# A change to a kernel

A Trainium2 kernel in raw Bass. Each change is traced through the code before it is run; then its result is given, and at the end why.

## The inputs

From the reference program:

~~~python
D_MODEL = 1024
BATCH = 1
SEQ = 512
DEPTH = 2
DEC_BATCH = 8
DEC_SEQ = 8
PAST_LEN = 4096
PAGE_SIZE = 128
HEAD_DIM = 64
H_A = 8
H_B = 8
H_C = D_MODEL // HEAD_DIM
D_A = H_A * HEAD_DIM
D_B = H_B * HEAD_DIM
D_C = H_C * HEAD_DIM
LORA_W = 64
LORA_A = 64
LORA_G = 128
RW_SPLITS = (D_A, 2 * D_A, 3 * D_A, 3 * D_A + LORA_W, 3 * D_A + LORA_W + LORA_A)
RW_COLS = 3 * D_A + LORA_W + LORA_A + LORA_G
FOX_COLS = 3 * D_B + H_B
EVEN_COLS = RW_COLS + FOX_COLS
ODD_COLS = 3 * D_C
D_FF = 4 * D_MODEL
DIL_PAIRS = ((128, 1), (512, 4), (2048, 16))
MAX_WINDOW = max(w for w, _ in DIL_PAIRS)
Q_BLOCK = 128
ROPE_THETA = 10000.0
NORM_EPS = 1e-6
LNX_EPS = 64e-5
ATTN_SCALE = HEAD_DIM ** -0.5
N_EVEN = (DEPTH + 1) // 2
N_ODD = DEPTH // 2
f32 = jnp.float32
kernel_name = "rwkv7_fox_dilated_hybrid_step"
~~~

The reference program's inputs, by name, type and shape:

~~~text
x_prompt: float32 [1, 512, 1024]
x_sample: float32 [8, 8, 1024]
cache_fox_k: float32 [1, 320, 128, 8, 64]
cache_fox_v: float32 [1, 320, 128, 8, 64]
cache_fox_logf: float32 [1, 320, 128, 8]
state_rwkv_wkv: float32 [1, 8, 8, 64, 64]
state_rwkv_shift: float32 [1, 8, 1792]
state_dil_k: float32 [1, 8, 2048, 16, 64]
state_dil_v: float32 [1, 8, 2048, 16, 64]
page_table: int32 [8, 32]
c_prompt: float32 [1, 1024]
c_sample: float32 [8, 1024]
ada_w: float32 [2, 2, 1024, 3072]
ada_b: float32 [2, 2, 3072]
norm_pre: float32 [2, 2, 1024]
norm_post: float32 [2, 2, 1024]
mlp_up: float32 [2, 1024, 4096]
mlp_down: float32 [2, 4096, 1024]
ev_w_in: float32 [1, 1024, 3336]
ev_w_out: float32 [1, 1024, 1024]
rw_mu: float32 [1, 1792]
rw_w0: float32 [1, 512]
rw_w2: float32 [1, 64, 512]
rw_a0: float32 [1, 512]
rw_a2: float32 [1, 64, 512]
rw_g2: float32 [1, 128, 512]
rw_k_k: float32 [1, 512]
rw_k_a: float32 [1, 512]
rw_r_k: float32 [1, 8, 64]
rw_lnx_w: float32 [1, 512]
rw_lnx_b: float32 [1, 512]
fox_b_f: float32 [1, 8]
od_w_in: float32 [1, 1024, 3072]
od_w_out: float32 [1, 1024, 1024]
~~~

## The kernel

This version passes the check below. Parts that the changes do not touch are left out, as marked.

~~~python
from contextlib import ExitStack
import numpy as np
import concourse.bass as bass
from concourse import mybir
P = 128
D = 1024
KC = D // P
NPR = 512
NSEQ, NNEW = 8, 8
NDEC = NSEQ * NNEW
TOK = NPR + NDEC
HALF = TOK // 2
NTILE = NPR // P
HD = 64
DA = 512
RWC, FXC, ODC = 14, 12, 24
RW_COLS = RWC * P
PAGES, PAGE = 32, 128
FF = 4096
DILT = 10
WIN = 2048
SCALE = HD ** -0.5
NEG = -1e30
NW = 4
# ... lines 25 to 30 stand in the diff
AX = mybir.AxisListType
RMAX = bass.bass_isa.ReduceOp.max
RADD = bass.bass_isa.ReduceOp.add
ds = bass.ds
def shape_constants():
    i = np.arange(P)
    a, b = i[:, None], i[None, :]
    one = lambda m: m.astype(np.float32)
    common = {
        "ident": one(a == b),
        "ones": np.ones((P, P), np.float32),
        "blockones": one(a // HD == b // HD),
# ... lines 43 to 53 left out
    seq, t = r // NNEW, r % NNEW
    later8 = np.zeros((P, NDEC))
    later8[:NDEC] = (seq[:, None] == seq[None, :]) & (t[:, None] > t[None, :])
    common["later8"] = later8
    own = np.zeros((P, NSEQ))
    own[:NDEC] = seq[:, None] == np.arange(NSEQ)[None, :]
    common["own"] = own
    mask_new = np.zeros((P, NDEC))
    mask_new[:NDEC] = np.where((seq[:, None] == seq[None, :]) & (t[:, None] <= t[None, :]), 0, NEG)
# ... lines 63 to 95 left out
    keys = dilated_keys()
# ... lines 97 to 114 left out
    def __init__(self, eng, sem, start=0):
        self.eng, self.sem, self.base, self.n = eng, sem, start, 0
# ... lines 117 to 124 left out
def build_trunk(nc, I, O):
# ... lines 126 to 128 left out
    def sem(name):
        count[0] += 1
        live.append(nc.alloc_semaphore(name=f"{name}_{count[0]}"))
        return live[-1]
# ... lines 133 to 145 left out
    def sb(scope, name, shape, dt=F32):
        count[0] += 1
        return scope.enter_context(nc.sbuf_tensor(f"{name}_{count[0]}", shape, dt))
    bank = [top.enter_context(nc.psum_tensor(f"bank{i}", [P, 512], F32)) for i in range(8)]
# ... lines 150 to 154 left out
    yT = sb(top, "yT", [P, KC, TOK])
    wring = [sb(top, f"wring{i}", [P, KC, P]) for i in range(NW)]
    cst = sb(top, "cst", [P, width(at_c)])
    C = {k: cst[:, o:o + n] for k, (o, n) in at_c.items()}
# ... lines 159 to 169 left out
    ident = C["ident"]
# ... lines 171 to 173 left out
    def wait_apart(eng, s, value):
        eng.wait_ge(s, value)
        eng.sem_inc(passed, 1)
    w_loaded = [sem(f"w_loaded{i}") for i in range(NW)]
    w_free = sem("w_free")
    def cols_of(w, first=0):
# ... lines 180 to 213 left out
    def load_and_turn():
        with ExitStack() as sc:
# ... lines 216 to 222 left out
            turned, vec_out, x_out, sig_ok, silu_ok, sct_ok = (sem(n) for n in ("turned", "vec_out", "x_out", "sig_ok", "silu_ok", "sct_ok"))
# ... lines 224 to 322 left out
    def rms_of(src):
        sq_even, sq_odd, sum_ok, std_ok, rstd_ok = (sem(n) for n in ("sq_even", "sq_odd", "sum_ok", "std_ok", "rstd_ok"))
# ... lines 325 to 334 left out
                    last = nc.tensor.matmul(bank[h][:, 0:HALF], C["ones"], hT[:, k, h * HALF:(h + 1) * HALF], start=(k == 0), stop=(k == KC - 1))
# ... lines 336 to 373 left out
    def add_to_stream(sub):
        on_act, on_pe, on_dve, rstd_ok = rms_of(yT)
        dstep, pstep, normed = sem("res_dve"), sem("res_pool"), sem("normed")
        G = 24 * sub + 16
        own = {"dve": (0, 1, 2, 3, 4), "pool": (5, 6, 7)}
# ... lines 379 to 477 left out
    def turn_rows(jobs, extra=None):
        turned, a_out, d_out = sem("row_turned"), sem("row_a"), sem("row_d")
        groups = []
        for src, c0, n, rows in jobs:
# ... lines 482 to 484 left out
        with nc.Block() as block:
# ... lines 486 to 504 left out
            def _(dve):
                for g, (src, c0, q, t, rows) in enumerate(groups):
                    if g % 2 == 1:
                        m = P if t < NTILE else NDEC
                        dve.wait_ge(turned, g + 1)
# ... lines 510 to 514 left out
    def store(eng, dst, src):
        n_stored[0] += 1
        eng.dma_start(dst, src).then_inc(stored, 16)
    def all_stored(eng):
        eng.wait_ge(stored, 16 * n_stored[0])
    def store_rows(rows, prompt_out, sample_out, wait=True):
# ... lines 521 to 525 left out
    def attend_prompt(npairs, qT, kT, vrows, chunk0, bias_mms):
        with ExitStack() as sc:
# ... lines 528 to 533 left out
            copied, score_ok, max_ok, exp_ok, inv_ok, norm_ok, pt_ok, ptc_ok, o_ok, oc_ok = (
                sem(n) for n in ("copied", "score_ok", "max_ok", "exp_ok", "inv_ok", "norm_ok", "pt_ok", "ptc_ok", "o_ok", "oc_ok"))
# ... lines 536 to 538 left out
            with nc.Block() as block:
                @block.gpsimd
                def _(pool):
                    pool.sem_inc(oc_ok, 0) if False else None
                @block.tensor
                def _(pe):
                    with pe.Fori(0, loops) as i:
                        def scores(u):
                            s, hp, qt = units[u]
# ... lines 548 to 550 left out
                            if u >= 4:
                                pe.wait_ge(exp_ok, i * NU + (u - 3))
# ... lines 553 to 555 left out
                            bias_mms(pe, b, i * 4 + 2 * s + hp, qt, n).then_inc(score_ok, 1)
                        def turn(u):
                            s, hp, qt = units[u]
                            pe.wait_ge(norm_ok, i * NU + u + 1)
                            if u >= 2:
                                pe.wait_ge(ptc_ok, i * NU + (u - 1))
                            for kt in range(qt + 1):
                                last = nc.tensor.transpose(bank[4 + u % 2][:, kt * P:(kt + 1) * P], prob[u % 3][:, kt * P:(kt + 1) * P], ident)
                            last.then_inc(pt_ok, 1)
                        def values(u):
                            s, hp, qt = units[u]
                            pe.wait_ge(ptc_ok, i * NU + u + 1)
                            if u >= 2:
                                pe.wait_ge(oc_ok, i * NU + (u - 1))
                            for kt in range(qt + 1):
                                last = nc.tensor.matmul(bank[6 + u % 2][64 * hp:64 * hp + 64, 0:P], VP[s][:, kt, 64 * hp:64 * hp + 64],
                                                        probT[u % 2][:, kt * P:(kt + 1) * P], start=(kt == 0), stop=(kt == qt))
                            last.then_inc(o_ok, 1)
# ... lines 574 to 585 left out
                def _(dve):
                    with dve.Fori(0, loops) as i:
                        for s in range(2):
                            pr = i * 2 + s
                            for dst, src in ((QP[s], qT), (KP[s], kT)):
                                nc.vector.tensor_scalar(dst[:, :], src[:, ds(pr, 1), 0:NPR].rearrange("p a n -> p (a n)"),
                                                        SCALE if dst is QP[s] else 1.0, None, ALU.mult).then_inc(copied, 1)
                            nc.vector.tensor_copy(VP[s][:, :, :], vrows[:, 0:NTILE, ds(pr * P, P)]).then_inc(copied, 1)
                        def maximum(u):
                            s, hp, qt = units[u]
                            dve.wait_ge(score_ok, i * NU + u + 1)
                            nc.vector.tensor_reduce(nmx[:, u % 4:u % 4 + 1], bank[u % 4][:, 0:P * (qt + 1)], AX.X, ALU.max, negate=True).then_inc(max_ok, 1)
                        def normalise(u):
                            s, hp, qt = units[u]
                            dve.wait_ge(exp_ok, i * NU + u + 1)
                            nc.vector.reciprocal(rinv[:, u % 4:u % 4 + 1], rsum[:, u % 4:u % 4 + 1]).then_inc(inv_ok, 1)
                            dve.wait_ge(inv_ok, i * NU + u + 1)
                            nc.vector.tensor_scalar(prob[u % 3][:, 0:P * (qt + 1)], prob[u % 3][:, 0:P * (qt + 1)], rinv[:, u % 4:u % 4 + 1], None,
                                                    ALU.mult).then_inc(norm_ok, 1)
                        def out(u):
                            s, hp, qt = units[u]
                            dve.wait_ge(o_ok, i * NU + u + 1)
                            dst = yT[64 * hp:64 * hp + 64, ds(i * 2 + (chunk0 + s), 1), qt * P:(qt + 1) * P].rearrange("p a n -> p (a n)")
                            nc.vector.tensor_copy(dst, bank[6 + u % 2][64 * hp:64 * hp + 64, 0:P]).then_inc(oc_ok, 1)
# ... lines 610 to 620 left out
                def _(act):
                    with act.Fori(0, loops) as i:
                        def exponent(u):
                            s, hp, qt = units[u]
                            act.wait_ge(max_ok, i * NU + u + 1)
                            if u >= 3:
                                act.wait_ge(pt_ok, i * NU + (u - 2))
                            nc.scalar.activation(prob[u % 3][:, 0:P * (qt + 1)], bank[u % 4][:, 0:P * (qt + 1)], ACT.Exp,
                                                 bias=nmx[:, u % 4:u % 4 + 1], accum_out=rsum[:, u % 4:u % 4 + 1]).then_inc(exp_ok, 1)
                        def copy_turned(u):
                            s, hp, qt = units[u]
                            act.wait_ge(pt_ok, i * NU + u + 1)
                            if u >= 2:
                                act.wait_ge(o_ok, i * NU + (u - 1))
                            nc.scalar.copy(probT[u % 2][:, 0:P * (qt + 1)], bank[4 + u % 2][:, 0:P * (qt + 1)]).then_inc(ptc_ok, 1)
                        exponent(0)
                        exponent(1)
                        for u in range(NU):
# ... lines 639 to 659 stand in the diff
                        body(g)
                else:
                    for g in range(first, NG):
                        body(g)
            def pipeline(eng, step):
                step(0, 0)
                with eng.Fori(0, nv // 2 - 1) as i:
                    step(i * 2 + 1, 1)
                    step(i * 2 + 2, 0)
                step(nv - 1, 1)
# ... lines 670 to 745 stand in the diff
                        scores(vs, par)
                        if type(vs) is int and vs == 0:
                            return
# ... lines 749 to 765 stand in the diff
                            act.wait_ge(sub_ok, vs)
                            st = ST[1 - par]
                            nc.scalar.activation(st[:, :, :], st[:, :, :], ACT.Exp).then_inc(exp_ok, 1)
                        if keys:
                            body(0, H, G)
                            groups(act, 1, body)
                    pipeline(act, step)
# ... lines 773 to 813 stand in the diff
                                                    ALU.add).then_inc(new_out, 1)
                            dve.wait_ge(sc_out, vs * (2 * NG) + (2 * NG + 2))
# ... lines 816 to 845 stand in the diff
            @block.vector
            def _(dve):
                nc.vector.memset(dst[:, :, :, :], 0.0).then_inc(zero, 1)
                dve.wait_ge(zero, 1)
                for half in range(halves):
                    for j in range(4):
                        for hp in range(2):
                            r = slice(64 * hp, 64 * hp + 64)
                            n[0] += 1
# ... lines 855 to 863 stand in the diff
            nbias = sb(outer, "nbias", [NDEC, NSEQ, 8, 8])
            lfrows = sb(outer, "lfrows", [P, 5, 8])
            with ExitStack() as sc:
                qkvT = sb(sc, "qkvT", [P, FXC, TOK])
                krows = sb(sc, "krows", [P, 5, 512])
                vrows = sb(sc, "vrows", [P, 5, 512])
                lf = sb(sc, "lf", [8, TOK])
                t1, t2 = sb(sc, "lf1", [8, TOK]), sb(sc, "lf2", [8, TOK])
                ncum = sb(sc, "ncum", [8, NPR])
                csel = sb(sc, "csel", [8, 8, NPR])
                f_mm, z_ok, e_ok, f_d = sem("f_mm"), sem("z_ok"), sem("e_ok"), sem("f_d")
                def f_pe(pe):
# ... lines 876 to 880 left out
                def f_dve(dve):
                    st = Steps(dve, f_d)
                    dve.wait_ge(f_mm, 1)
                    for h in range(2):
                        nc.vector.tensor_scalar(lf[:, h * HALF:(h + 1) * HALF], bank[4 + h][0:8, 0:HALF], bf_sb[:, 0:1], None, ALU.add).then_inc(z_ok, 1)
# ... lines 886 to 888 left out
                    st(nc.vector.tensor_tensor(lf[:, :], t1[:, :], t2[:, :], ALU.subtract))
                    st(nc.vector.tensor_tensor_scan(ncum[:, :], C["ones"][0:8, 0:1].to_broadcast([8, NPR]), lf[:, 0:NPR], 0.0, ALU.mult, ALU.add))
                    st(nc.vector.scalar_tensor_tensor(csel[:, :, :], ncum[:, :].unsqueeze(1).to_broadcast([8, 8, NPR]), -1.0,
                                                      C["sel8"][0:8, :].unsqueeze(2).to_broadcast([8, 8, NPR]), ALU.mult, ALU.mult))
# ... lines 893 to 901 left out
                def pe_extra(pe):
# ... lines 903 to 907 left out
                    nc.tensor.matmul(bank[5][0:NDEC, 0:8], C["later8"][0:NDEC, :], lfrows[0:NDEC, 4, :], start=True, stop=True).then_inc(nb_ok, 1)
                def dve_extra(dve):
# ... lines 910 to 913 left out
                    nc.vector.tensor_tensor(nbias[:, :, :, :].rearrange("p b h q -> p b h q"),
                                            bank[5][0:NDEC, 0:8].unsqueeze(1).unsqueeze(3).to_broadcast([NDEC, NSEQ, 8, 8]),
                                            C["mask_new"][0:NDEC, :].rearrange("p (b q) -> p b q", b=NSEQ).unsqueeze(2).to_broadcast([NDEC, NSEQ, 8, 8]),
                                            ALU.add).then_inc(new_c, 1)
                    nc.vector.tensor_copy(KNEW[:, :, :], qkvT[:, 4:8, NPR:TOK]).then_inc(new_c, 1)
                    nc.vector.tensor_copy(VNEW[:, :], vrows[0:NDEC, 4, :]).then_inc(new_c, 1) if False else None
# ... lines 920 to 925 left out
                with nc.Block() as block:
                    @block.vector
                    def _(dve):
                        nc.vector.tensor_copy(VNEW[:, :], vrows[0:NDEC, 4, :]).then_inc(vn, 1)
                        dve.wait_ge(vn, 1)
                def bias_mms(pe, b, head, qt, n):
                    nc.tensor.matmul(b[:, 0:n], C["ones"][0:8, :], csel[:, ds(head, 1), 0:n].rearrange("p a n -> p (a n)"), start=False, stop=False)
# ... lines 933 to 938 left out
            with ExitStack() as sc:
# ... lines 940 to 943 left out
                own_ok, t_ok, t_out, r_ok, r_out = (sem(n) for n in ("own_ok", "t_ok", "t_out", "r_ok", "r_out"))
                src = I["cache_fox_logf"][0].rearrange("n p h -> n (p h)")
                with nc.Block() as block:
                    @block.sync
                    def _(sp):
                        with sp.Fori(0, NSEQ // 2) as i:
                            for s in range(2):
                                wait_apart(sp, t_ok, i * 2 + (s + 1))
                                for p in range(PAGES):
                                    page = sp.value_load(pt_sb[0:1, ds(i * (2 * PAGES) + s * PAGES + p, 1)], min_val=0, max_val=319)
                                    sp.dma_start(lfp[s][p:p + 1, :], src[ds(page, 1), :]).then_inc(lf_in[s], 16)
                    @block.tensor
                    def _(pe):
                        pe.sem_inc(t_ok, 2)
                        pe.wait_ge(own_ok, 1)
# ... lines 959 to 971 left out
                                nc.tensor.matmul(o, C["ones"], lft[s][:, :, PAGES:2 * PAGES], start=False, stop=False)
                                nc.tensor.matmul(o, C["ones"][0:NDEC, :],
                                                 lown[:, ds(b, 1), :].rearrange("p a h -> p (a h)").unsqueeze(2).to_broadcast([NDEC, 8, PAGES]),
                                                 start=False, stop=True).then_inc(r_ok, 1)
                    @block.vector
                    def _(dve):
                        dve.sem_inc(t_out, 2)
                        dve.sem_inc(r_out, 2)
                        nc.vector.tensor_tensor(lown[:, :, :], lfrows[0:NDEC, 4, :].unsqueeze(1).to_broadcast([NDEC, NSEQ, 8]),
                                                C["own"][0:NDEC, :].unsqueeze(2).to_broadcast([NDEC, NSEQ, 8]), ALU.mult).then_inc(own_ok, 1)
                        with dve.Fori(0, NSEQ // 2) as i:
                            for s in range(2):
# ... lines 984 to 987 left out
                                nc.vector.tensor_copy(decay[:, ds(b, 1), :, :].rearrange("p a h g -> p (a h g)"), bank[2 + s][:, 0:256]).then_inc(r_out, 1)
            def load_page(cache):
                src = I[cache][0].rearrange("n p h d -> n p (h d)")
                def load(sp, vs, par, tile, slot, dst, done):
                    page = sp.value_load(pt_sb[0:1, ds(vs * PAGES + tile, 1)], min_val=0, max_val=319)
                    sp.dma_start(dst[:, :], src[ds(page, 1), :, :].rearrange("a p n -> p (a n)")).then_inc(done, 16)
                return load
            def bias_of(vs, t0, n):
# ... lines 996 to 999 left out
    def rwkv():
        with ExitStack() as sc:
# ... lines 1002 to 1064 left out
            with nc.Block() as block:
# ... lines 1066 to 1085 left out
                def _(pe):
                    pe.wait_ge(th, 2)
                    for j, (kind, c) in enumerate(jobs):
# ... lines 1089 to 1091 left out
                        src = (tw, p[64:128, 12, :], tg)[kind]
# ... lines 1093 to 1108 left out
            halves = [(c, h, slice(h * HALF, (h + 1) * HALF)) for c in range(4) for h in range(2)]
# ... lines 1110 to 1167 left out
            X = pfl[:, 1024:2048].rearrange("p (h t) -> p h t", h=8)
# ... lines 1169 to 1254 left out
            def prompt_chunks(t):
                rr, ro, uu, uo, ss, so, yy, yo = (sem(n) for n in ("rr", "ro", "uu", "uo", "ss", "so", "yy", "yo"))
                s1_ = sem("s1_")
                with nc.Block() as block:
                    @block.tensor
                    def _(pe):
                        for q in range(2):
# ... lines 1262 to 1267 left out
                            for pr in range(4):
                                nc.tensor.matmul(bank[4 * q][r, pr * P:(pr + 1) * P], e[:, pr, 0, cols], sbd[:, pr, :], start=True, stop=False,
                                                 skip_group_check=True)
# ... lines 1271 to 1284 left out
                            for h in range(8):
                                pr, hb, hc = h // 2, slice(64 * (h % 2), 64 * (h % 2) + 64), slice(h * 64, h * 64 + 64)
                                if h % 2 == 0:
                                    nc.tensor.matmul(bank[4 * q + 3][:, pr * 64:pr * 64 + 64], sbd[:, pr, :], e[:, pr, 1, cols], start=True, stop=False,
                                                     skip_group_check=True)
# ... lines 1290 to 1325 left out
    def sample_chunks(env):
        p, d, e, bonus, am, XT, row, rsb, nU, sT, pend = (env[k] for k in ("p", "d", "e", "bonus", "am", "XT", "row", "rsb", "nU", "sT", "pend"))
        pfl = flat(p)
        halves = env["halves"]
# ... lines 1330 to 1337 left out
        with nc.Block() as block:
# ... lines 1339 to 1400 left out
            def _(dve):
# ... lines 1402 to 1411 left out
                nc.vector.tensor_tensor(e[:, :, 0, cols], bank[5][:, 0:256].rearrange("p (a t) -> p a t", a=4), sxt[:, :, 1, :], ALU.add).then_inc(y_o, 1)
                own = C["own"][0:NDEC, :].unsqueeze(2).to_broadcast([NDEC, NSEQ, 64])
# ... lines 1414 to 1421 left out
                for a in range(4):
                    nc.vector.tensor_tensor(s0T[:, a, :, :], bank[a][:, :].rearrange("p (b v) -> p b v", b=NSEQ), s0T[:, a, :, :], ALU.add).then_inc(st_a, 1)
                dve.wait_ge(st_a, 4)
                for a in range(4):
                    nc.vector.tensor_tensor(s0T[:, a, :, :], s0T[:, a, :, :], pend[:, a, 8:16].unsqueeze(2).to_broadcast([P, NSEQ, 64]), ALU.mult).then_inc(st_o, 1)
# ... lines 1427 to 1435 left out
        with nc.Block() as block:
# ... lines 1437 to 1442 left out
            def _(pe):
                for c in range(4):
                    for h in range(2):
                        last = nc.tensor.matmul(bank[2 * c + h][:, 0:HALF], C["blockones"], y[:, c, h * HALF:(h + 1) * HALF], start=True, stop=True)
                last.then_inc(m_ok, 1)
                pe.wait_ge(sq, 9)
                for c in range(4):
                    for h in range(2):
                        last = nc.tensor.matmul(bank[2 * c + h][:, 0:HALF], C["blockones"], z[:, c, h * HALF:(h + 1) * HALF], start=True, stop=True)
                last.then_inc(v_ok, 1)
            @block.scalar
            def _(act):
                act.wait_ge(v_ok, 1)
                for c, h, cs_ in halves:
                    nc.scalar.activation(z[:, c, cs_], bank[2 * c + h][:, 0:HALF], ACT.Sqrt, bias=eps_lnx, scale=1.0 / HD).then_inc(sd_ok, 1)
            @block.vector
            def _(dve):
                dve.wait_ge(m_ok, 1)
                for c, h, cs_ in halves:
                    nc.vector.scalar_tensor_tensor(y[:, c, cs_], bank[2 * c + h][:, 0:HALF], -1.0 / HD, y[:, c, cs_], ALU.mult, ALU.add).then_inc(sq, 1)
                dve.wait_ge(sq, 8)
                nc.vector.tensor_tensor(z, y, y, ALU.mult).then_inc(sq, 1)
                dve.wait_ge(sd_ok, 8)
                st = Steps(dve, fin)
                st(nc.vector.reciprocal(z, z))
                st(nc.vector.tensor_tensor(y, y, z, ALU.mult))
                for c in range(4):
                    st.go(nc.vector.tensor_scalar(y[:, c, :], y[:, c, :], vec[:, V_LW + c:V_LW + c + 1], vec[:, V_LB + c:V_LB + c + 1], ALU.mult, ALU.add))
                st.settle()
                st(nc.vector.tensor_tensor(y, y, bonus[:, :, :], ALU.add))
                st(nc.vector.tensor_tensor(yT[:, 0:4, :], yT[:, 0:4, :], y, ALU.mult))
    def dilated():
# ... lines 1475 to 1481 stand in the diff
            with nc.Block() as block:
                @block.sync
                def _(sp):
                    sp.dma_start(oc_[:, :], I["cst_odd"]).then_inc(oc_in, 16)
                    sp.wait_ge(oc_in, 16)
            with ExitStack() as sc:
                qkvT = sb(sc, "qkvTd", [P, ODC, TOK])
                project(ODIN, hT, *plain_copies(qkvT))
                sw_ok, sin_ok, cos_ok, rot = (sem(n) for n in ("sw_ok", "sin_ok", "cos_ok", "rot"))
                with nc.Block() as block:
                    @block.tensor
                    def _(pe):
# ... lines 1494 to 1505 left out
                    def _(dve):
                        for c in range(16):
# ... lines 1508 to 1511 left out
                            for h in range(2):
                                cs_ = slice(h * HALF, (h + 1) * HALF)
# ... lines 1514 to 1516 left out
                            nc.vector.tensor_tensor(qkvT[:, c, :], qkvT[:, c, :], t, ALU.add).then_inc(rot, 1)
# ... lines 1518 to 1529 left out
                with nc.Block() as block:
                    @block.vector
                    def _(dve):
                        nc.vector.tensor_copy(KNEW[:, :, :], qkvT[:, 8:16, NPR:TOK]).then_inc(nw, 1)
                        nc.vector.tensor_copy(VNEW[:, :], vrows[0:NDEC, 4, :]).then_inc(nw, 1)
# ... lines 1535 to 1542 left out
            def load_tile(name):
                src = I[name][0].rearrange("b w h d -> b w (h d)")
                early = src.rearrange("b (g r) n -> b g r n", r=16)
                def load(sp, vs, par, tile, slot, dst, done):
                    b = (vs - par) // 2 if type(vs) is int else None
                    seq = b if b is not None else seq_of(vs, par)
# ... lines 1549 to 1553 left out
                    sp.dma_start(dst[:, :], a).then_inc(done, 16)
# ... lines 1555 to 1569 left out
    with top:
# ... lines 1571 to 1576 left out
        with nc.Block() as block:
            @block.vector
            def _(dve):
                nc.vector.tensor_copy(yT[:, :, :], hT[:, :, :]).then_inc(swap_back, 1)
# ... lines 1581 to 1588 left out
        with nc.Block() as block:
            @block.vector
            def _(dve):
                nc.vector.tensor_copy(yT[:, :, :], hT[:, :, :]).then_inc(swap_back, 1)
# ... lines 1593 to 1626 left out
~~~

## The check

Each version is built for the chip and then run in the instruction-level simulator with its race detector on. The run must end, and the outputs must be finite and agree with the reference within bounds. A version can fail by a data race, a semaphore race, a deadlock, NaN or inf, wrong values, a read of memory that it has not written, or a refusal by the build. The simulator fills memory that was never written with NaN and refuses most reads of bytes that still belong to an earlier tile.

## Change 1, to the kernel above

~~~diff
--- before.py
+++ after.py
@@ -25,6 +25,7 @@
 BODY = 8
 INV_SQRT_E = float(np.exp(np.float64(-0.5)))
 F32 = mybir.dt.float32
+F16 = mybir.dt.float16
 I32 = mybir.dt.int32
 ALU = mybir.AluOpType
 ACT = mybir.ActivationFunctionType
@@ -639,21 +640,31 @@
                             if u + 2 < NU:
                                 exponent(u + 2)
                             copy_turned(u)
-    def attend_past(nv, nt, G, chunk0, QB, KNEW, VNEW, load_k, load_v, bias_of, new_bias_of, halves):
+    def attend_past(nv, nt, G, chunk0, Q, KNEW, VNEW, load_k, load_v, bias_of, new_bias_of, halves):
+        QB, QH, QL = Q
         NG = nt // G
         H = G // 2
+        NB = 4
+        LAG = 2
+        turned = [bank[i] for i in (0, 1, 6, 7)]
+        assert G % NB == 0 or (NG == 1 and 2 * nt % NB == 0)
+        buf = lambda par, k: (par * nt + k) % NB
         with ExitStack() as sc:
             K = [sb(sc, f"kslot{i}", [P, 512]) for i in range(G)]
             V = [sb(sc, f"vslot{i}", [P, 512]) for i in range(G)]
-            KT = [sb(sc, f"KT{i}", [P, 512]) for i in range(2)]
+            KH = [sb(sc, f"KH{i}", [P, 512], F16) for i in range(NB)]
+            KL = [sb(sc, f"KL{i}", [P, 512], F16) for i in range(NB)]
             ST = [sb(sc, f"ST{i}", [P, nt + 1, 64]) for i in range(2)]
-            cmx, amx, csum, asum, ainv = (sb(sc, n, [P, 2, 64]) for n in ("cmx", "amx", "csum", "asum", "ainv"))
+            cmx, amx, csum = (sb(sc, n, [P, 2, 64]) for n in ("cmx", "amx", "csum"))
+            ainv = sb(sc, "ainv", [64, 1])
+            OM = sb(sc, "OM", [64, 8, 64])
+            OD = sb(sc, "OD", [64, nv, 64])
             k_in = [sem(f"k_in{i}") for i in range(G)]
             v_in = [sem(f"v_in{i}") for i in range(G)]
-            kt_ok, kt_out, sc_ok, sc_out, new_ok, new_out, v_used, o_ok, o_out = (
-                sem(n) for n in ("kt_ok", "kt_out", "sc_ok", "sc_out", "new_ok", "new_out", "v_used", "o_ok", "o_out"))
-            cmx_ok, amx_ok, sub_ok, exp_ok, csum_ok, asum_ok, inv_ok, clear = (
-                sem(n) for n in ("cmx_ok", "amx_ok", "sub_ok", "exp_ok", "csum_ok", "asum_ok", "inv_ok", "clear"))
+            kt_ok, hi_out, lo_out, sc_ok, sc_out, new_ok, new_out, v_used, o_ok, o_out = (
+                sem(n) for n in ("kt_ok", "hi_out", "lo_out", "sc_ok", "sc_out", "new_ok", "new_out", "v_used", "o_ok", "o_out"))
+            cmx_ok, amx_ok, sub_ok, exp_ok, csum_ok, inv_ok, own_ok, clear, back_ok, back_out = (
+                sem(n) for n in ("cmx_ok", "amx_ok", "sub_ok", "exp_ok", "csum_ok", "inv_ok", "own_ok", "clear", "back_ok", "back_out"))
             def groups(eng, first, body):
                 if NG - first > 1:
                     with eng.Fori(first, NG) as g:
@@ -670,76 +681,67 @@
             with nc.Block() as block:
                 @block.sync
                 def _(sp):
-                    def keys(vs, par):
+                    def step(vs, par):
                         def body(g):
                             for k in range(G):
                                 wait_apart(sp, kt_ok, vs * nt + (g * G + k + 1))
                                 load_k(sp, vs, par, g * G + k, k, K[k], k_in[k])
                         groups(sp, 0, body)
-                    def values(vs, par):
-                        def body(g):
-                            for k in range(G):
-                                wait_apart(sp, v_used, vs * nt + (g * G + k + 1))
-                                load_v(sp, vs, par, g * G + k, k, V[k], v_in[k])
-                        groups(sp, 0, body)
-                    def step(vs, par):
-                        keys(vs, par)
-                        if type(vs) is int and vs == 0:
-                            return
-                        values(vs - 1, 1 - par)
                     pipeline(sp, step)
-                    values(nv - 1, 1)
                 @block.tensor
                 def _(pe):
                     pe.sem_inc(kt_ok, G)
                     pe.sem_inc(v_used, G)
                     pe.sem_inc(o_ok, 1)
                     def scores(vs, par):
-                        def body(g):
-                            def turn(k):
-                                pe.wait_ge(k_in[k], (vs * NG + g + 1) * 16)
-                                pe.wait_ge(kt_out, vs * nt + (g * G + k + 1))
-                                for j in range(4):
-                                    last = nc.tensor.transpose(bank[k % 2][:, j * P:(j + 1) * P], K[k][:, j * P:(j + 1) * P], ident)
-                                last.then_inc(kt_ok, 1)
-                            def products(k):
-                                pe.wait_ge(kt_out, vs * nt + (g * G + k + 3))
-                                if k % H == 0:
-                                    pe.wait_ge(sc_out, vs * (2 * NG) + (g * 2 + k // H + 1))
-                                for j in range(4):
-                                    last = nc.tensor.matmul(bank[2 + k // H][:, (k % H) * 64 + 16 * j:(k % H) * 64 + 16 * j + 16],
-                                                            KT[k % 2][:, j * P:(j + 1) * P],
-                                                            QB[:, ds(vs, 1), j, :].rearrange("p a n -> p (a n)"),
-                                                            start=True, stop=True)
-                                last.then_inc(sc_ok, 1)
-                            turn(0)
-                            for k in range(1, G):
-                                turn(k)
-                                products(k - 1)
-                            products(G - 1)
-                        groups(pe, 0, body)
+                        q = lambda t, j: t[:, ds(vs, 1), j, :].rearrange("p a n -> p (a n)")
+                        def turn(g, k):
+                            b = turned[buf(par, k)]
+                            pe.wait_ge(k_in[k], (vs * NG + g + 1) * 16)
+                            pe.wait_ge(lo_out, vs * nt + (g * G + k + 1))
+                            for j in range(4):
+                                last = nc.tensor.transpose(b[:, j * P:(j + 1) * P], K[k][:, j * P:(j + 1) * P], ident)
+                            last.then_inc(kt_ok, 1)
+                        def products(g, k):
+                            i = buf(par, k)
+                            wait_apart(pe, lo_out, vs * nt + (g * G + k + NB + 1))
+                            if k % H == 0:
+                                wait_apart(pe, sc_out, vs * (2 * NG) + (g * 2 + k // H + 1))
+                            for j in range(4):
+                                o = bank[2 + k // H][:, (k % H) * 64 + 16 * j:(k % H) * 64 + 16 * j + 16]
+                                jc = slice(j * P, (j + 1) * P)
+                                nc.tensor.matmul(o, KH[i][:, jc], q(QH, j), start=True, stop=False)
+                                nc.tensor.matmul(o, KH[i][:, jc], q(QL, j), start=False, stop=False)
+                                last = nc.tensor.matmul(o, KL[i][:, jc], q(QH, j), start=False, stop=True)
+                            last.then_inc(sc_ok, 1)
+                        def body(g, first=False):
+                            for k in range(G):
+                                turn(g, k)
+                                if k >= LAG:
+                                    products(g, k - LAG)
+                                elif not first:
+                                    products(g - 1, k - LAG + G)
+                        body(0, True)
+                        groups(pe, 1, body)
+                        for k in range(G - LAG, G):
+                            products(NG - 1, k)
                         wait_apart(pe, new_out, vs + 1)
                         for j in range(4):
                             c = j + 4 * (par if halves == 2 else 0)
-                            last = nc.tensor.matmul(bank[4][0:NDEC, 16 * j:16 * j + 16], KNEW[:, c, :],
-                                                    QB[:, ds(vs, 1), j, :].rearrange("p a n -> p (a n)"), start=True, stop=True)
+                            last = nc.tensor.matmul(bank[4][0:NDEC, 16 * j:16 * j + 16], KNEW[:, c, :], q(QB, j), start=True, stop=True)
                         last.then_inc(new_ok, 1)
                     def values(vs, par):
+                        st = ST[par]
                         pe.wait_ge(exp_ok, vs + 1)
-                        pe.wait_ge(o_out, vs + 1)
-                        for j in range(4):
-                            c = j + 4 * (par if halves == 2 else 0)
-                            nc.tensor.matmul(bank[5 + par][:, 16 * j:16 * j + 16], VNEW[:, c * P:(c + 1) * P],
-                                             ST[par][0:NDEC, nt, 16 * j:16 * j + 16], start=(j == 0), stop=False, skip_group_check=True)
-                        def body(g):
-                            for k in range(G):
-                                pe.wait_ge(v_in[k], (vs * NG + g + 1) * 16)
-                                for j in range(4):
-                                    last = nc.tensor.matmul(bank[5 + par][:, 16 * j:16 * j + 16], V[k][:, j * P:(j + 1) * P],
-                                                            ST[par][:, ds(g * G + k, 1), 16 * j:16 * j + 16].rearrange("p a n -> p (a n)"),
-                                                            start=False, stop=True, skip_group_check=True)
-                                last.then_inc(v_used, 1)
-                        groups(pe, 0, body)
+                        wait_apart(pe, o_out, vs + 1)
+                        half = 512 * (par if halves == 2 else 0)
+                        nc.tensor.matmul(bank[5][0:64, :], st[0:NDEC, nt, :], VNEW[:, half:half + 512], start=True, stop=False)
+                        for n in range(nt):
+                            g, k = n // G, n % G
+                            pe.wait_ge(v_in[k], vs * (16 * NG) + 16 * (g + 1))
+                            nc.tensor.matmul(bank[5][0:64, :], st[:, n, :], V[k][:, :], start=False, stop=(n == nt - 1)).then_inc(v_used, 1)
+                        pe.wait_ge(csum_ok, vs + 1)
+                        nc.tensor.matmul(bank[4][0:64, 64:65], csum[:, par, :], C["ones"][:, 0:1], start=True, stop=True)
                         pe.wait_ge(v_used, vs * nt + (nt + G))
                         pe.sem_inc(o_ok, 1)
                     def step(vs, par):
@@ -749,17 +751,21 @@
                         values(vs - 1, 1 - par)
                     pipeline(pe, step)
                     values(nv - 1, 1)
+                    pe.wait_ge(o_out, nv + 1)
+                    for vs in range(nv):
+                        last = nc.tensor.transpose(bank[vs // 8][0:64, (vs % 8) * 64:(vs % 8) * 64 + 64], OD[:, vs, :], ident[0:64, 0:64])
+                    last.then_inc(back_ok, 1)
                 @block.scalar
                 def _(act):
-                    act.sem_inc(kt_out, 2)
                     def step(vs, par, keys=True):
                         first = type(vs) is int and vs == 0
                         def body(g, lo=0, hi=G):
                             for k in range(lo, hi):
+                                i = buf(par, k)
                                 act.wait_ge(kt_ok, vs * nt + (g * G + k + 1 + G))
-                                if not (first and type(g) is int and g == 0 and k < 2):
-                                    act.wait_ge(sc_ok, vs * nt + (g * G + k - 1))
-                                nc.scalar.copy(KT[k % 2][:, :], bank[k % 2][:, :]).then_inc(kt_out, 1)
+                                if not (first and type(g) is int and g == 0 and k < NB):
+                                    act.wait_ge(sc_ok, vs * nt + (g * G + k + 1 - NB))
+                                nc.scalar.copy(KH[i][:, :], turned[i][:, :]).then_inc(hi_out, 1)
                         if keys:
                             body(0, 0, H)
                         if not first:
@@ -773,41 +779,56 @@
                     step(nv, 0, keys=False)
                 @block.gpsimd
                 def _(pool):
+                    def values(vs, par):
+                        def body(g):
+                            for k in range(G):
+                                wait_apart(pool, v_used, vs * nt + (g * G + k + 1))
+                                load_v(pool, vs, par, g * G + k, k, V[k], v_in[k])
+                        groups(pool, 0, body)
                     def step(vs, par):
+                        if not (type(vs) is int and vs == 0):
+                            values(vs - 1, 1 - par)
                         wait_apart(pool, cmx_ok, vs + 1)
                         nc.gpsimd.partition_all_reduce(amx[:, par, :], cmx[:, par, :], P, RMAX).then_inc(amx_ok, 1)
-                        wait_apart(pool, csum_ok, vs + 1)
-                        nc.gpsimd.partition_all_reduce(asum[:, par, :], csum[:, par, :], P, RADD).then_inc(asum_ok, 1)
                     pipeline(pool, step)
+                    values(nv - 1, 1)
                 @block.vector
                 def _(dve):
+                    dve.sem_inc(lo_out, NB)
                     dve.sem_inc(sc_out, 2)
                     dve.sem_inc(new_out, 1)
-                    dve.sem_inc(o_out, 2)
+                    dve.sem_inc(o_out, 1)
                     def step(vs, par, keys=True):
                         first = type(vs) is int and vs == 0
+                        st, q = ST[1 - par], 1 - par
+                        def low(g, k):
+                            i = buf(par, k)
+                            dve.wait_ge(hi_out, vs * nt + (g * G + k + 1))
+                            nc.vector.tensor_tensor(KL[i][:, :], turned[i][:, :], KH[i][:, :], ALU.subtract).then_inc(lo_out, 1)
                         def half(g, hf):
                             dve.wait_ge(sc_ok, vs * nt + (g * G + (hf + 1) * H))
                             t0 = g * G + hf * H
                             out = ST[par][:, ds(t0, H), :].rearrange("p t (h q) -> p t h q", h=8)
                             nc.vector.tensor_tensor(out, bank[2 + hf][:, 0:64 * H].rearrange("p (t h q) -> p t h q", t=H, h=8),
                                                     bias_of(vs, t0, H), ALU.add).then_inc(sc_out, 1)
-                        def body(g):
-                            half(g, 0)
-                            half(g, 1)
+                        def body(g, start=False):
+                            for k in range(G):
+                                low(g, k)
+                                if k == LAG and not start:
+                                    half(g - 1, 1)
+                                if k == H + LAG:
+                                    half(g, 0)
+                                if start and k == LAG and not first:
+                                    dve.wait_ge(amx_ok, vs)
+                                    nc.vector.tensor_tensor(st[:, :, :], st[:, :, :], amx[:, q, :].unsqueeze(1).to_broadcast([P, nt + 1, 64]),
+                                                            ALU.subtract).then_inc(sub_ok, 1)
                         if keys:
                             if not first:
                                 dve.wait_ge(o_ok, vs)
-                            half(0, 0)
                             nc.vector.memset(ST[par][NDEC:P, nt, :], NEG).then_inc(clear, 1)
-                        if not first:
-                            st, q = ST[1 - par], 1 - par
-                            dve.wait_ge(amx_ok, vs)
-                            nc.vector.tensor_tensor(st[:, :, :], st[:, :, :], amx[:, q, :].unsqueeze(1).to_broadcast([P, nt + 1, 64]),
-                                                    ALU.subtract).then_inc(sub_ok, 1)
-                        if keys:
-                            half(0, 1)
+                            body(0, True)
                             groups(dve, 1, body)
+                            half(NG - 1, 1)
                             dve.wait_ge(new_ok, vs + 1)
                             nc.vector.tensor_tensor(ST[par][0:NDEC, nt, :].rearrange("p (h q) -> p h q", h=8),
                                                     bank[4][0:NDEC, 0:64].rearrange("p (h q) -> p h q", h=8), new_bias_of(vs, par),
@@ -816,30 +837,35 @@
                             dve.wait_ge(new_out, vs + 2)
                             dve.wait_ge(clear, vs + 1)
                             nc.vector.tensor_reduce(cmx[:, par, :], ST[par][:, :, :].rearrange("p t c -> p c t"), AX.X, ALU.max).then_inc(cmx_ok, 1)
+                        else:
+                            dve.wait_ge(amx_ok, vs)
+                            nc.vector.tensor_tensor(st[:, :, :], st[:, :, :], amx[:, q, :].unsqueeze(1).to_broadcast([P, nt + 1, 64]),
+                                                    ALU.subtract).then_inc(sub_ok, 1)
                         if not first:
                             dve.wait_ge(exp_ok, vs)
                             nc.vector.tensor_reduce(csum[:, q, :], st[:, :, :].rearrange("p t c -> p c t"), AX.X, ALU.add).then_inc(csum_ok, 1)
-                            dve.wait_ge(asum_ok, vs)
-                            nc.vector.reciprocal(ainv[:, q, :], asum[:, q, :]).then_inc(inv_ok, 1)
+                            dve.wait_ge(o_ok, vs + 1)
+                            nc.vector.reciprocal(ainv[:, :], bank[4][0:64, 64:65]).then_inc(inv_ok, 1)
                             dve.wait_ge(inv_ok, vs)
-                            dve.wait_ge(o_ok, vs + 1)
-                            if halves == 2:
-                                seq = (vs - 1 - q) // 2 if type(vs) is int else None
-                            for hp in range(2):
-                                r = slice(64 * hp, 64 * hp + 64)
-                                if halves == 2:
-                                    c = chunk0 + 4 * q
-                                    col = (vs - 1 - q) * 4 + NPR
-                                else:
-                                    c = chunk0
-                                    col = (vs - 1) * 8 + NPR
-                                last = nc.vector.tensor_tensor(yT[r, c:c + 4, ds(col, 8)],
-                                                               bank[5 + q][r, 0:64].rearrange("p (j a q) -> p j a q", j=4, a=2)[:, :, hp, :],
-                                                               ainv[r, q, :].rearrange("p (j a q) -> p j a q", j=4, a=2)[:, :, hp, :], ALU.mult)
-                            last.then_inc(o_out, 1)
+                            nc.vector.scalar_tensor_tensor(OM[:, :, :], bank[5][0:64, :].rearrange("p (h d) -> p h d", h=8), ainv[:, 0:1],
+                                                           C["own"][0:64, :].unsqueeze(2).to_broadcast([64, 8, 64]), ALU.mult, ALU.mult).then_inc(own_ok, 1)
+                            dve.wait_ge(own_ok, vs)
+                            nc.vector.tensor_reduce(OD[:, ds(vs - 1, 1), :].rearrange("p a d -> p (a d)"), OM[:, :, :].rearrange("p h d -> p d h"),
+                                                    AX.X, ALU.add).then_inc(o_out, 1)
                     pipeline(dve, step)
                     step(nv, 0, keys=False)
-    def build_queries(dst, src, nch, halves):
+                    dve.wait_ge(back_ok, 1)
+                    for vb in range(nv // 8):
+                        nb = 8 // halves
+                        for half_ in range(halves):
+                            for hp in range(2):
+                                c, col = chunk0 + 4 * half_, NPR + vb * nb * 8
+                                src = bank[vb][0:64, :].rearrange("d (b e j a q) -> d e a b j q", b=nb, e=halves, j=4, a=2)[:, half_, hp]
+                                dst = yT[64 * hp:64 * hp + 64, c:c + 4, col:col + nb * 8].rearrange("d j (b q) -> d b j q", b=nb)
+                                nc.vector.tensor_copy(dst, src).then_inc(back_out, 1)
+                    dve.wait_ge(back_out, (nv // 8) * halves * 2)
+    def build_queries(Q, src, nch, halves):
+        dst, high, rest = Q
         zero, qb_ok = sem("zero"), sem("qb_ok")
         n = [0]
         with nc.Block() as block:
@@ -855,9 +881,13 @@
                             nc.vector.tensor_scalar(dst[r, half::halves, j, 8 * hp:8 * hp + 8], dec(src[r, 4 * half + j, NPR:TOK]), SCALE, None,
                                                     ALU.mult).then_inc(qb_ok, 1)
                 dve.wait_ge(qb_ok, n[0])
+                nc.vector.tensor_copy(high[:, :, :, :], dst[:, :, :, :]).then_inc(qb_ok, 1)
+                dve.wait_ge(qb_ok, n[0] + 1)
+                nc.vector.tensor_tensor(rest[:, :, :, :], dst[:, :, :, :], high[:, :, :, :], ALU.subtract).then_inc(qb_ok, 1)
+                dve.wait_ge(qb_ok, n[0] + 2)
     def fox():
         with ExitStack() as outer:
-            QB = sb(outer, "QB", [P, NSEQ, 4, 16])
+            QB = [sb(outer, n, [P, NSEQ, 4, 16], dt) for n, dt in (("QB", F32), ("QH", F16), ("QL", F16))]
             KNEW = sb(outer, "KNEW", [P, 4, NDEC])
             VNEW = sb(outer, "VNEW", [NDEC, 512])
             decay = sb(outer, "decay", [P, NSEQ, 8, PAGES])
@@ -1475,7 +1505,7 @@
         with ExitStack() as outer:
             oc_ = sb(outer, "oc_", [P, width(at_od)])
             R = {k: oc_[:, o:o + n] for k, (o, n) in at_od.items()}
-            QB = sb(outer, "QBd", [P, 2 * NSEQ, 4, 16])
+            QB = [sb(outer, n, [P, 2 * NSEQ, 4, 16], dt) for n, dt in (("QBd", F32), ("QHd", F16), ("QLd", F16))]
             KNEW = sb(outer, "KNEWd", [P, 8, NDEC])
             VNEW = sb(outer, "VNEWd", [NDEC, D])
             oc_in = sem("oc_in")
~~~

### Trace

1. The hunks, in order.
 - The dtype `F16` is added.
 - `attend_past` takes `Q = (QB, QH, QL)`. Four turn banks (0, 1, 6, 7), `KH`/`KL` fp16 rings of NB = 4, `ainv` [64,1], `OM` and `OD` appear. `KT`, `asum` and bank 6 as an output are gone. New semaphores are `hi_out`, `lo_out`, `own_ok`, `back_ok` and `back_out`.
 - SP loads only K; V loads move to Pool.
 - PE `scores` is pipelined with LAG = 2. `values` puts a [64,512] sum in bank 5 and the column sum in bank 4 column 64. A closing transpose goes into banks 0 and up.
 - ACT writes `KH`. DVE writes `KL`, staggers the halves, masks and reduces into `OD`, then copies into `yT`.
 - `build_queries` also makes high and rest. `fox` and `dilated` allocate the triples.

2. Are the turn buffers reused safely? Fox has nt = 32 and the assert wants G a multiple of 4, so `buf` is k % 4. Dilated has nt = 10. If NG = 1, G = 10, then par 1 starts at (10+0)%4 = 2, continuing after tile 9, which used 1. `turn` of tile n waits `lo_out >= n+1` against a start of 4, so low(n-4) has finished. That low followed `hi_out` of n-4, so both readers of the bank are done. For n = 0..3 the start value passes the wait. ACT and DVE never meet on a bank, because `dve.wait_ge(hi_out, ...)` stands between them.

3. Is `KH[i]` overwritten while matmuls read it? ACT waits `sc_ok >= n+1-4`, meaning products(n-4) finished, and skips this only for the first four tiles. `low` follows `hi_out`, so `KL[i]` inherits the order. `products` waits `lo_out >= n+NB+1`, which is real count n+1 and so implies both halves of tile n.

4. Does the staggering deadlock? Take G = 8, H = 4. `products(g,0)` comes after turn(2) and needs half (g-1,0), done at k = 6 of the previous group. `products(g,4)` comes after turn(6) and needs half(g-1,1), which DVE issues after low(g,2). half(g-1,1) needs products(g-1,7), issued after turn(g,1). half(g,0) after low(6) needs products(3), issued after turn(5). With G = 10, H = 5, half(0,0) is at k = 7 and needs products(4), after turn(6). No cycle is found.

5. Does moving V to Pool close a cycle? Pool step vs loads V of vs-1 and can block until PE `values(vs-1)` runs. That follows scores(vs) and needs `exp_ok >= vs`, from ACT after `sub_ok`, from DVE after `amx_ok >= vs`, which Pool gave in step vs-1. Nothing there up to the start of `values(vs-1)` needs Pool step vs. Each `v_in[k]` has one DMA in flight, since the next load waits `v_used`. Slots remain ordered.

6. Is the new output arithmetic right? `st[:, n, :]` as stationary gives rows (h, q), and V gives columns (h', d). `own` is row//8 == column, so the mask keeps h = h'. The reduce over h leaves `OD[row, vs, d]`. `ainv` is per row, from the `csum` columns against ones. Rows NDEC..127 of slot nt hold NEG and become 0 after Exp. After the closing transpose, column (vs%8)*64 + (j a q) agrees with the rearrangement, with e = vs % 2 for two halves. The fp16 split keeps hi*hi, hi*lo and lo*hi, losing only lo*lo.

7. How is bank 4 column 64 handed to DVE? PE issues, in order:
 `pe.wait_ge(csum_ok, vs + 1)`
 `nc.tensor.matmul(bank[4][0:64, 64:65], csum[:, par, :], C["ones"][:, 0:1], start=True, stop=True)`
 `pe.wait_ge(v_used, vs * nt + (nt + G))`
 `pe.sem_inc(o_ok, 1)`.
 The matmul has no `then_inc`. Which later line carries its completion? `v_used` is raised by the nt matmuls on V, all issued before it. For vs = 0, nt = 10, G = 10 the wait is for 20, reached by the tenth V matmul. It says nothing about the column sum.

8. Does `sem_inc(o_ok)` itself wait for the matmul? The Trainium skill's PSUM page says semaphore operations are sequencer instructions, and the sequencer waits only for earlier instructions to be dispatched; an increment on a trailing one is not a completion signal. The old code agrees: it waited on `v_used`, raised by its last matmuls, before the same `sem_inc`. That wait no longer covers the last write.

9. Is there another ordering on the reader's side? DVE does `dve.wait_ge(o_ok, vs + 1)` and then `nc.vector.reciprocal(ainv[:, :], bank[4][0:64, 64:65])`. The earlier DVE waits are `exp_ok` and its own work up to `csum_ok`, all before the matmul can start. At vs = 1: o_ok starts at 1 and becomes 2 after values(0), perhaps with the column sum still in flight. Nothing else separates PE's write of bank 4, quadrants 0 and 1, from DVE's read there. The same holds in every trip. The window is real because the matmul waits for `csum_ok`, while the V matmuls can have finished long before.

10. Other handovers of bank 4. The new-token scores of vs+1 write columns 0:64 after products that waited on `lo_out` of step vs+1; DVE issued those after `wait_ge(inv_ok, vs)`, so the reciprocal has ended. The column sum's write follows `csum_ok`, later than DVE's bias add of the same step, which `new_out >= vs+2` confirmed. `csum[q]` being rewritten two steps on rests on the same weak `o_ok`, though other PE completions stand between.

11. Bank 5: `values` waits `o_out >= vs+1` from a start of 1, after the reduce that itself followed `own_ok`. The `OM` rewrite follows an `o_ok` raised after that wait. The closing transposes wait `o_out >= nv+1`, and banks 0 and 1 are idle by then. `back_ok` hangs on the last transpose, and TensorE matmuls complete in order.

12. Operands: the score matmuls in `products` pair fp16 with fp16; values pair fp32 with fp32, 512 columns, one bank. `low` takes one PSUM input and one SBUF input. Pool touches no PSUM. The added space is about 13 KiB in dilated; the total cannot be formed from the printed lines.

13. Ranking: no build refusal or deadlock shows. The unsignalled column-sum matmul leaves its PSUM write unordered with DVE's reciprocal in every `values` call, on all schedules as an ordering fault. A stale sum could also give wrong numbers, but the race detector should report the access pair first. The forecast is a data race on bank 4.

Verdict before the run: it fails with a data race (chance of passing: 8 in 100).

### Result

The version failed with a data race.

~~~text
PsumBankConflict: PSUM bank conflict (core 0): DVE READ(bank4) and the earlier PE WRITE(bank4) both use PSUM bank 4, partitions 0-31, and nothing orders them: the earlier instruction is PE instruction #2498 and engine DVE is only synchronized with PE instructions through #2497.
Prior Instruction I-5893 :  PE Matmult wait:S[csum_ok_183]>=R[PE_tmp_5313] out=[dt.float32@bank4_set+64:[[512, 64], [1, 1]]] in=[dt.float32@cst_8_set+128:[[852, 128], [1, 1]], dt.float32@csum_149_set:[[128, 128], [1, 64]]] start_tensor_calc=True stop_tensor_calc=True tile_size=(128, 64) tile_position=(0, 0) 
Current Instruction I-8612 : DVE Reciprocal wait:S[o_ok_177]>=R[DVE_tmp_8589] out=[dt.float32@ainv_150_set:[[1, 64], [1, 1]]] in=[dt.float32@bank4_set+64:[[512, 64], [1, 1]]]  update:S[inv_ok_184]++1
~~~

## Trying a fix

Step 7 found this fault: PE #2498 is its column-sum matmul (`wait:S[csum_ok_183]`, `bank4_set+64`), and #2497 is the last PE work that `v_used` and then `o_ok_177` vouch for before DVE's Reciprocal. This repair puts that matmul's completion ahead of `sem_inc(o_ok, 1)`. A separate count leaves Pool's `v_used` arithmetic alone.

~~~diff
--- before.py
+++ after.py
@@ -662,4 +662,5 @@
             k_in = [sem(f"k_in{i}") for i in range(G)]
             v_in = [sem(f"v_in{i}") for i in range(G)]
+            col_ok = sem("col_ok")
             kt_ok, hi_out, lo_out, sc_ok, sc_out, new_ok, new_out, v_used, o_ok, o_out = (
                 sem(n) for n in ("kt_ok", "hi_out", "lo_out", "sc_ok", "sc_out", "new_ok", "new_out", "v_used", "o_ok", "o_out"))
@@ -742,6 +743,7 @@
                             nc.tensor.matmul(bank[5][0:64, :], st[:, n, :], V[k][:, :], start=False, stop=(n == nt - 1)).then_inc(v_used, 1)
                         pe.wait_ge(csum_ok, vs + 1)
-                        nc.tensor.matmul(bank[4][0:64, 64:65], csum[:, par, :], C["ones"][:, 0:1], start=True, stop=True)
+                        nc.tensor.matmul(bank[4][0:64, 64:65], csum[:, par, :], C["ones"][:, 0:1], start=True, stop=True).then_inc(col_ok, 1)
                         pe.wait_ge(v_used, vs * nt + (nt + G))
+                        pe.wait_ge(col_ok, vs + 1)
                         pe.sem_inc(o_ok, 1)
                     def step(vs, par):
~~~

`col_ok` starts at 0 and rises once per `values` call, so `vs + 1` is exact, and `o_ok` now follows both the V matmuls and the column sum. The wait also covers the reuse of `csum`. It needs nothing from DVE beyond `csum_ok`, so no cycle appears. One semaphore is added. The remaining risk is a later fault that the first one hid, in the masked reduce, the closing transposes or the dilated pass. Chance of passing: 82 in 100.

The patched version passed the check.

The pass confirms that counting the column-sum matmul's completion cures the reported fault. It also shows no later fault in the masked reduce, the closing transposes or the dilated pass, though the patched version was not run on a chip. All of the change stays. PE now waits out the column sum before it issues later work. The printed lines show no other handover to mend.

## Why change 1 failed

The deciding rule comes from the Trainium skill's PSUM page: a sequencer semaphore operation waits for earlier engine instructions to be dispatched, not completed. In the earlier kernel the last PSUM writes of `values` raised `v_used` themselves, so the wait on it covered them before `sem_inc(o_ok, 1)`.

A chip is exposed too: the same page says that a TensorE write and a VectorE read of one bank and quadrant at once raise `PSUM_COLLISION` and mostly return wrong data, and a late write would leave a stale sum.

The trace in hindsight. Steps 7 to 9 decided it: the missing increment, the dispatch-only `sem_inc`, and no other order on DVE's side. Recounted, 20 for `v_used` and 2 for `o_ok` after `values(0)` hold. G = 8 in step 4 is assumed, since fox's call is left out; G = 10 follows from the assert with nt = 10 if G divides nt; dilated's call is left out too. Step 6 is wrong that the fp16 split loses only lo*lo: `KL` and `QL` are themselves rounded to fp16, so low bits of the remainders are lost as well. The outputs still agreed within the bounds.

The rewrite of `csum` in step 10 was already ordered before the patch: DVE first waits on `sc_ok` counts raised by score matmuls issued after the column sum, and matmuls complete in program order. The `col_ok` wait covers it as well. Its argument for the new-token write of bank 4 held in the run with no wait added there. The pass also shows no failure from the Pool loads or the ring reuse in the simulator.

To carry over. When a change adds a matmul between the last signalled matmul and a standalone `sem_inc` that hands PSUM to another engine, check that a wait or an explicit drain before the `sem_inc` covers the new matmul's own completion, or that the reader waits on a count which that matmul, or a later one, raises itself.
